# A change to a kernel

A Trainium2 kernel in Tile. Each change is traced through the code before it is run; then its result is given, and at the end why.

## The inputs

From the reference program:

~~~python
D_MODEL = 2048
BATCH = 1
SEQ = 512
DEPTH = 1
A_HEADS = 16
A_KV_HEADS = 4
A_HEAD_DIM = 64
A_GROUP = A_HEADS // A_KV_HEADS
WINDOW = 128
A_BLOCK = 128
A_Q_WIDTH = A_HEADS * A_HEAD_DIM
A_KV_WIDTH = A_KV_HEADS * A_HEAD_DIM
N_BUCKETS = 32
MAX_DISTANCE = 128
B_HEADS = 4
B_KEY_DIM = 128
B_VAL_DIM = 256
B_QK_WIDTH = B_HEADS * B_KEY_DIM
B_V_WIDTH = B_HEADS * B_VAL_DIM
B_GATE_RANK = 16
B_GATE_TAU = 16.0
B_CHUNK = 64
D_FF = -(-(8 * D_MODEL) // (3 * 256)) * 256
EPS = 1e-6
NEG_INF = -1e30
IN_SPLITS = (A_Q_WIDTH, A_KV_WIDTH, A_KV_WIDTH,
             B_QK_WIDTH, B_QK_WIDTH, B_V_WIDTH, B_GATE_RANK, B_V_WIDTH,
             D_MODEL, D_MODEL)
IN_WIDTH = sum(IN_SPLITS)
kernel_name = "hybrid_swa_sink_gla_gated_merge"
_drawn_inputs = setup_inputs
def setup_inputs(seed: int = 0) -> dict:
    key = jax.random.key(seed)
    ks = jax.random.split(key, 20)
    L = DEPTH
    def w(k, shape, fan_in):
        return jax.random.normal(k, shape, jnp.float32) * (fan_in ** -0.5)
    def gain(k, shape):
        return 1.0 + 0.02 * jax.random.normal(k, shape, jnp.float32)
    return {
        "x": jax.random.normal(ks[0], (BATCH, SEQ, D_MODEL), jnp.float32),
        "norm_mix_g": gain(ks[1], (L, D_MODEL)),
        "w_in": w(ks[2], (L, D_MODEL, IN_WIDTH), D_MODEL),
        "sinks": 0.5 * jax.random.normal(ks[3], (L, A_HEADS), jnp.float32),
        "rel_bias": 0.5 * jax.random.normal(ks[4], (N_BUCKETS, A_HEADS), jnp.float32),
        "w_gate_up": w(ks[5], (L, B_GATE_RANK, B_QK_WIDTH), B_GATE_RANK),
        "b_gate": 0.1 * jax.random.normal(ks[6], (L, B_QK_WIDTH), jnp.float32),
        "gla_norm_g": gain(ks[7], (L, B_VAL_DIM)),
        "w_proj_a": w(ks[8], (L, A_Q_WIDTH, D_MODEL), A_Q_WIDTH),
        "w_proj_b": w(ks[9], (L, B_V_WIDTH, D_MODEL), B_V_WIDTH),
        "w_out": w(ks[10], (L, D_MODEL, D_MODEL), D_MODEL),
        "norm_ffn_g": gain(ks[11], (L, D_MODEL)),
        "w_ffn_gate": w(ks[12], (L, D_MODEL, D_FF), D_MODEL),
        "w_ffn_up": w(ks[13], (L, D_MODEL, D_FF), D_MODEL),
        "w_ffn_down": w(ks[14], (L, D_FF, D_MODEL), D_FF),
        "norm_final_g": gain(ks[15], (D_MODEL,)),
    }
def setup_inputs(seed=0):
    import zlib
    import numpy as np
    out = dict(_drawn_inputs(seed))
    spreads = {}
    factors = {'norm_mix_g': 3.677,
     'sinks': 64.0,
     'b_gate': 3.666,
     'gla_norm_g': 8.0,
     'norm_ffn_g': 12.559,
     'norm_final_g': 7.537}
    for name, (base, spread) in spreads.items():
        noise = np.random.default_rng([zlib.crc32(name.encode()), seed]).standard_normal(out[name].shape)
        drawn = base * np.exp(spread * noise) if base else spread * noise
        out[name] = __import__('jax').numpy.asarray(drawn.astype(out[name].dtype))
    for name, factor in factors.items():
        out[name] = (out[name] * factor).astype(out[name].dtype)
    return out
~~~

## The kernel

This version passes the check below. Parts that the changes do not touch are left out, as marked.

~~~python
# ... lines 1 to 5 stand in the diff
from concourse import mybir
from concourse.masks import make_identity
from concourse._compat import with_exitstack
F32 = mybir.dt.float32
F32R = mybir.dt.float32r
U8 = mybir.dt.uint8
AF = mybir.ActivationFunctionType
ALU = mybir.AluOpType
AX = mybir.AxisListType
P = 128
D = 2048
T = 512
KD = D // P
NT = T // P
A_HEADS, A_KV, HD = 16, 4, 64
WINDOW = 128
N_BUCKETS, MAX_DISTANCE = 32, 128
B_HEADS, DK, DV, CHUNK = 4, 128, 256, 64
NCH = T // CHUNK
RANK = 16
TAU = 16.0
FF = 5632
NB = FF // T
EPS = 1e-6
NEG_INF = -1e30
QA0 = 0
KA0 = QA0 + A_HEADS * HD
VA0 = KA0 + A_KV * HD
QB0 = VA0 + A_KV * HD
KB0 = QB0 + B_HEADS * DK
VB0 = KB0 + B_HEADS * DK
GL0 = VB0 + B_HEADS * DV
OG0 = GL0 + RANK
# ... lines 39 to 45 stand in the diff
    outside = np.full((A_HEADS, TLEN), NEG_INF, np.float32)
    for t in range(TLEN):
        dist = 255 - t
        if 0 <= dist < WINDOW:
            if dist < max_exact:
                bucket = dist
            else:
                bucket = max_exact + int(
                    math.log(dist / max_exact)
                    / math.log(MAX_DISTANCE / max_exact)
                    * (N_BUCKETS - max_exact)
                )
                bucket = min(bucket, N_BUCKETS - 1)
            onehot[bucket, t] = 1.0
# ... lines 60 to 94 stand in the diff
    DRAM = bass.MemoryType.DRAM
    const = ctx.enter_context(tc.tile_pool(name="const", bufs=1))
    wpool = ctx.enter_context(tc.tile_pool(name="wpool", bufs=2))
    tpool = ctx.enter_context(tc.tile_pool(name="tpool", bufs=N_SLOTS))
    small = ctx.enter_context(tc.tile_pool(name="small", bufs=4))
    psm = ctx.enter_context(tc.tile_pool(name="psm", bufs=4, space=PSUM))
    psa = ctx.enter_context(tc.tile_pool(name="psa", bufs=4, space=PSUM))
    dram = ctx.enter_context(tc.tile_pool(name="dram", bufs=1, space=DRAM))
    def slot(name, dtype=F32):
        return tpool.tile([P, T], dtype, tag="t", name=name)
    def mm_bank(name):
# ... lines 106 to 154 stand in the diff
        nc.vector.tensor_scalar(
            out=ms, in0=ssq, scalar1=1.0 / n, scalar2=EPS, op0=ALU.mult, op1=ALU.add
        )
# ... lines 158 to 175 stand in the diff
                rhs=ones[:, 0:1],
# ... lines 177 to 244 stand in the diff
    nc.sync.dma_start(rbt, rel_bias)
    outm = slot("outm")
    nc.sync.dma_start(outm[0:A_HEADS, 0:TLEN], outside)
    ps_rb = aux_bank("ps_rb")
    nc.tensor.matmul(
        ps_rb[0:A_HEADS, 0:TLEN], lhsT=rbt, rhs=oh[0:N_BUCKETS, 0:TLEN], start=True, stop=True
    )
    by_dist = slot("by_dist")
    nc.vector.tensor_tensor(
        out=by_dist[0:A_HEADS, 0:TLEN],
# ... lines 255 to 263 left out
    for m in range(2):
        kf = slot(f"kf_{m}")
        nc.vector.tensor_tensor(out=kf, in0=kv_banks[m], in1=rb1, op=ALU.mult)
        for half in range(2):
            g = 2 * m + half
            rows = slice(half * HD, (half + 1) * HD)
# ... lines 270 to 278 left out
    for m in range(2):
        vf = slot(f"vf_{m}")
        nc.vector.tensor_tensor(out=vf, in0=kv_banks[2 + m], in1=rb1, op=ALU.mult)
        bank = aux_bank(f"ps_v_{m}")
# ... lines 283 to 286 left out
        for n in range(NT):
            src = bank[:, n * P : (n + 1) * P].rearrange("p (g d) -> p g d", g=2)
            hi = vst[n][:, 2 * m : 2 * m + 2, 0, :]
            nc.scalar.copy(hi, src)
            nc.vector.tensor_tensor(
                out=vst[n][:, 2 * m : 2 * m + 2, 1, :],
                in0=src,
                in1=hi.bitcast(F32),
# ... lines 295 to 301 stand in the diff
        mx = small.tile([P, 4], F32, tag="mx", name=f"mx_{g}_{n}")
        den = small.tile([P, 4], F32, tag="den", name=f"den_{g}_{n}")
        ss = []
        for hp in range(2):
            ps = aux_bank(f"ps_s_{g}_{n}_{hp}").rearrange("p (h k) -> p h k", h=2)
            for hh in range(2):
                q = qs[2 * hp + hh][:, n * P : (n + 1) * P]
                nc.tensor.matmul(ps[:, hh, 0:nk], lhsT=q, rhs=kh[g][:, keys], start=True, stop=False)
                nc.tensor.matmul(ps[:, hh, 0:nk], lhsT=q, rhs=kl[g][:, keys], start=False, stop=True)
# ... lines 311 to 324 left out
        nc.scalar.activation(es, es, AF.Exp)
        for h in range(4):
            s = ss[h // 2][:, h % 2, 0:nk]
            nc.scalar.activation(
                s, s, AF.Exp, bias=nmx[:, h : h + 1], accum_out=den[:, h : h + 1]
            )
        rden = small.tile([P, 4], F32, tag="rden", name=f"rden_{g}_{n}")
        nc.vector.tensor_tensor(out=den, in0=den, in1=es, op=ALU.add)
        nc.vector.reciprocal(rden, den)
# ... lines 334 to 339 stand in the diff
            for h in range(4):
                nc.tensor.transpose(
                    out=bank[:, h * P : (h + 1) * P],
                    in_=ss[h // 2][:, h % 2, kb * P : (kb + 1) * P],
                    identity=ident,
                )
            ph = slot(f"ph_{g}_{n}_{kb}", F32R)
            pl = slot(f"pl_{g}_{n}_{kb}", F32R)
            split(ph, pl, bank)
            pTs.append((ph, pl))
        po = aux_bank(f"ps_o_{g}_{n}")
        for i, (ph, pl) in enumerate(pTs):
            v = vst[n - len(pTs) + 1 + i][:, g, :, :].rearrange("p s d -> p (s d)")
            nc.tensor.matmul(po, lhsT=v, rhs=ph, start=(i == 0), stop=False)
            nc.tensor.matmul(po, lhsT=v, rhs=pl, start=False, stop=(i == len(pTs) - 1))
        part = slot(f"part_{g}_{n}")
        nc.scalar.copy(part[0:HD], po[HD:P])
        for h in range(4):
            nc.vector.tensor_tensor(
                out=oA[2 * g + h // 2][(h % 2) * HD : (h % 2 + 1) * HD, n * P : (n + 1) * P],
                in0=po[0:HD, h * P : (h + 1) * P],
# ... lines 361 to 366 stand in the diff
            b = slot(f"bias_{g}_{hp}").rearrange("p (h k) -> p h k", h=2)
            h0 = 4 * g + 2 * hp
            src = bass.AP(
                bias_d.tensor,
                bias_d.offset + h0 * P * TLEN + (P - 1),
                [[TLEN - 1, P], [P * TLEN, 2], [1, 2 * P]],
# ... lines 373 to 379 stand in the diff
            nc.vector.tensor_tensor(out=qf, in0=banks[m], in1=rb1, op=ALU.mult)
            for half in range(2):
                rows = slice(half * HD, (half + 1) * HD)
                other = slice((1 - half) * HD, (2 - half) * HD)
                q = slot(f"q_{g}_{m}_{half}", F32R)
                nc.scalar.activation(q[rows], qf[rows], AF.Copy, scale=HD**-0.5)
                nc.vector.scalar_tensor_tensor(
                    out=q[other],
                    in0=qf[rows],
                    scalar=HD**-0.5,
                    in1=q[rows].bitcast(F32),
                    op0=ALU.mult,
                    op1=ALU.subtract,
# ... lines 393 to 469 stand in the diff
        az = slot(f"az_{h}")
        nc.scalar.activation(az, ps_z, AF.Abs, bias=bcol)
        nc.scalar.activation(az, az, AF.Exp, scale=-1.0)
        nc.scalar.activation(az, az, AF.Ln, bias=1.0)
        lg = slot(f"lg_{h}")
        nc.vector.tensor_scalar(
            out=lg, in0=ps_z, scalar1=bcol, scalar2=0.0, op0=ALU.add, op1=ALU.min
        )
        nc.vector.tensor_tensor(out=lg, in0=lg, in1=az, op=ALU.subtract)
        b = slot(f"b_{h}")
# ... lines 480 to 564 stand in the diff
            s2 = slot(f"obsq_{h}_{m}")
            nc.scalar.activation(s2, o, AF.Square)
            if sq is None:
# ... lines 568 to 594 stand in the diff
            hs.append(slot(f"{name}h_{i}", F32R))
# ... lines 596 to 639 stand in the diff
                in0=hT,
                scalar=gcol,
                in1=zh[m].bitcast(F32),
                op0=ALU.mult,
                op1=ALU.subtract,
            )
            if m == 0:
                nc.scalar.activation(hsq, hT, AF.Square)
            else:
# ... lines 649 to 681 stand in the diff
                fh.append(slot(f"fh_{blk}_{pair}_{m}", F32R))
# ... lines 683 to 761 stand in the diff
~~~

## The check

Each version is built for the chip and then run in the instruction-level simulator with its race detector on. The run must end, and the outputs must be finite and agree with the reference within bounds. A version can fail by a data race, a semaphore race, a deadlock, NaN or inf, wrong values, a read of memory that it has not written, or a refusal by the build. The simulator fills memory that was never written with NaN and refuses most reads of bytes that still belong to an earlier tile. Tile gives a tile its slot at its first write; tiles of one tag take their slots in the order in which the code first writes them, while other ready work may be reordered; a deadlock over slots is found when the kernel is built.

## Change 1, to the kernel above

~~~diff
--- before.py
+++ after.py
@@ -1,5 +1,6 @@
 import math
 from contextlib import ExitStack
+from functools import partial
 import numpy as np
 import concourse.bass as bass
 import concourse.tile as tile
@@ -39,7 +40,8 @@
 GA0 = OG0 + B_HEADS * DV
 GB0 = GA0 + D
 TLEN = 383
-N_SLOTS = 70
+N_SLOTS = 69
+CW = 2048
 def shape_constants():
     max_exact = N_BUCKETS // 2
     onehot = np.zeros((N_BUCKETS, TLEN), np.float32)
@@ -60,35 +62,68 @@
             outside[:, t] = 0.0
     s = np.arange(P)[:, None]
     c = np.arange(T)[None, :] % P
-    causal = ((s // CHUNK == c // CHUNK) & (s <= c)).astype(np.float32)
+    seen = ((s // CHUNK == c // CHUNK) & (s <= c)) | (s // CHUNK < c // CHUNK)
     carry = np.ones((P, T), np.float32)
     carry[:, ::CHUNK] = 0.0
-    return {"onehot": onehot, "outside": outside, "causal": causal, "carry": carry}
+    return {"onehot": onehot, "outside": outside, "seen": seen.astype(np.float32), "carry": carry}
+def weight_pieces(w_in, w_proj_a, w_proj_b, w_out, w_ffn_gate, w_ffn_up, w_ffn_down):
+    pieces = []
+    def cut(w, r0, c0, nk, cols):
+        block = w[r0 : r0 + nk * P, c0 : c0 + cols].reshape(nk, P, cols)
+        pieces.append(block.transpose(1, 0, 2).reshape(P, CW))
+    def pair(w, c0):
+        for r0 in range(0, w.shape[0], 8 * P):
+            cut(w, r0, c0, 8, 2 * P)
+    def wide(w, c0):
+        for r0 in range(0, w.shape[0], T):
+            cut(w, r0, c0, 4, T)
+    wide(w_in, KA0)
+    for g in range(A_KV):
+        pair(w_in, QA0 + g * 2 * P)
+    for c in range(2):
+        wide(w_in, VB0 + c * T)
+        pair(w_in, QB0 + c * 2 * P)
+        pair(w_in, KB0 + c * 2 * P)
+        for h in (2 * c, 2 * c + 1):
+            pair(w_in, OG0 + h * DV)
+    for gate, w in ((GA0, w_proj_a), (GB0, w_proj_b)):
+        for m0 in range(0, KD, 2):
+            pair(w_in, gate + m0 * P)
+            pair(w, m0 * P)
+    for m0 in range(0, KD, 2):
+        pair(w_out, m0 * P)
+    def up(blk):
+        for c0 in (blk * T, blk * T + 2 * P):
+            pair(w_ffn_gate, c0)
+            pair(w_ffn_up, c0)
+    up(0)
+    for blk in range(NB):
+        if blk + 1 < NB:
+            up(blk + 1)
+        for _ in range(2 if blk == NB - 1 else 1):
+            for dq in range(4):
+                cut(w_ffn_down, blk * T, dq * T, 4, T)
+    return np.stack(pieces)
 @with_exitstack
 def hybrid_layer(
     ctx: ExitStack,
     tc: tile.TileContext,
-    x: bass.AP,
-    norm_mix_g: bass.AP,
-    w_in: bass.AP,
+    xT: bass.AP,
+    g_mix: bass.AP,
+    pieces: bass.AP,
+    w_low: bass.AP,
     sinks: bass.AP,
     rel_bias: bass.AP,
     w_gate_up: bass.AP,
     b_gate: bass.AP,
     gla_norm_g: bass.AP,
-    w_proj_a: bass.AP,
-    w_proj_b: bass.AP,
-    w_out: bass.AP,
-    norm_ffn_g: bass.AP,
-    w_ffn_gate: bass.AP,
-    w_ffn_up: bass.AP,
-    w_ffn_down: bass.AP,
-    norm_final_g: bass.AP,
+    g_ffn: bass.AP,
+    g_final: bass.AP,
     onehot: bass.AP,
     outside: bass.AP,
-    causal: bass.AP,
+    seen: bass.AP,
     carry: bass.AP,
-    out: bass.AP,
+    outT: bass.AP,
 ):
     nc = tc.nc
     PSUM = bass.MemoryType.PSUM
@@ -106,49 +141,59 @@
         return psm.tile([P, T], F32, tag="mm", name=name)
     def aux_bank(name):
         return psa.tile([P, T], F32, tag="aux", name=name)
+    def const_from(src, name):
+        t = const.tile(list(src.shape), F32, name=name)
+        nc.sync.dma_start(t, src)
+        return t
+    g_mix_sb = const_from(g_mix, "g_mix_sb")
     ident = const.tile([P, P], F32, name="ident")
     make_identity(nc, ident)
     ones = const.tile([P, P], F32, name="ones")
     nc.vector.memset(ones, 1.0)
     halves = const.tile([P, 4], F32, name="halves")
     nc.vector.memset(halves, -0.5)
-    g_mix = const.tile([P, KD], F32, name="g_mix")
-    with nc.allow_non_contiguous_dma(reason="a gain per partition"):
-        nc.sync.dma_start(g_mix, norm_mix_g[0].rearrange("(k p) -> p k", p=P))
+    mA_d = dram.tile([KD, P, T], F32, name="mA_d")
+    bias_d = dram.tile([A_HEADS, P, TLEN], F32, name="bias_d")
     def split(dst_hi, dst_lo, src):
         nc.scalar.copy(dst_hi, src)
         nc.vector.tensor_tensor(out=dst_lo, in0=src, in1=dst_hi.bitcast(F32), op=ALU.subtract)
-    def load_w(src, ko, cols, name):
-        wf = wpool.tile([P, ko, cols], F32, tag="wf", name=f"wf_{name}")
-        nc.sync.dma_start(wf, src.rearrange("(k p) c -> p k c", p=P))
-        wh = wpool.tile([P, ko, cols], F32R, tag="wh", name=f"wh_{name}")
-        wl = wpool.tile([P, ko, cols], F32R, tag="wl", name=f"wl_{name}")
-        split(wh, wl, wf)
-        return wh, wl
+    n_pieces = pieces.shape[0]
+    ahead = []
+    def load_piece(i):
+        wf = wpool.tile([P, CW], F32, tag="wf", name=f"wf_{i}")
+        wh = wpool.tile([P, CW], F32R, tag="wh", name=f"wh_{i}")
+        wl = wpool.tile([P, CW], F32R, tag="wl", name=f"wl_{i}")
+        if i:
+            nc.sync.dma_start(wf, pieces[i])
+            split(wh, wl, wf)
+        ahead.append((wf, wh, wl))
+    taken = [0]
+    side = []
+    pace = [4]
+    def next_piece(cols):
+        i = taken[0]
+        taken[0] += 1
+        if i + 1 < n_pieces:
+            load_piece(i + 1)
+        _, wh, wl = ahead[i]
+        for _ in range(pace[0]):
+            if side:
+                side.pop(0)()
+        return (t.rearrange("p (k c) -> p k c", c=cols) for t in (wh, wl))
     def mm3(ps, ah, al, bh, bl, first, last):
         nc.tensor.matmul(ps, lhsT=ah, rhs=bh, start=first, stop=False)
         nc.tensor.matmul(ps, lhsT=ah, rhs=bl, start=False, stop=False)
         nc.tensor.matmul(ps, lhsT=al, rhs=bh, start=False, stop=last)
-    def project(w, col, rows, rh, rl, name, width=2):
-        nk = rows // P
-        per = 2048 // (P * width)
-        banks = [mm_bank(f"ps_{name}_{m}") for m in range(width)]
-        for k0 in range(0, nk, per):
-            wh, wl = load_w(
-                w[k0 * P : (k0 + per) * P, col : col + P * width], per, P * width, f"{name}_{k0}"
-            )
-            for m in range(width):
-                for j in range(per):
+    def project(rh, rl, name):
+        nk = len(rh)
+        banks = [mm_bank(f"ps_{name}_{m}") for m in range(2)]
+        for k0 in range(0, nk, 8):
+            wh, wl = next_piece(2 * P)
+            for m in range(2):
+                cols = slice(m * P, (m + 1) * P)
+                for j in range(8):
                     k = k0 + j
-                    mm3(
-                        banks[m],
-                        wh[:, j, m * P : (m + 1) * P],
-                        wl[:, j, m * P : (m + 1) * P],
-                        rh[k],
-                        rl[k],
-                        k == 0,
-                        k == nk - 1,
-                    )
+                    mm3(banks[m], wh[:, j, cols], wl[:, j, cols], rh[k], rl[k], k == 0, k == nk - 1)
         return banks
     def inv_rms(ssq, n, name, cols=4):
         ms = small.tile([P, cols], F32, tag="ms", name=f"ms_{name}")
@@ -158,18 +203,18 @@
         r = small.tile([P, cols], F32, tag="rstd", name=f"rstd_{name}")
         nc.gpsimd.tensor_tensor(out=r, in0=ms, in1=halves[:, :cols], op=ALU.pow)
         return r
-    def across(r, name):
+    def across(r, name, cols=4):
         bank = aux_bank(f"ps_b_{name}")
-        for tt in range(NT):
+        for tt in range(cols):
             diag = small.tile([P, P], F32, tag="diag", name=f"diag_{name}_{tt}")
             nc.vector.tensor_scalar_mul(diag, ident, r[:, tt : tt + 1])
             nc.tensor.matmul(
                 bank[:, tt * P : (tt + 1) * P], lhsT=ones, rhs=diag, start=True, stop=True
             )
         return bank
-    def token_sums(sq, name):
+    def token_sums(sq, name, cols=4):
         bank = aux_bank(f"ps_s_{name}")
-        for tt in range(NT):
+        for tt in range(cols):
             nc.tensor.matmul(
                 bank[:, tt : tt + 1],
                 lhsT=sq[:, tt * P : (tt + 1) * P],
@@ -177,68 +222,54 @@
                 start=True,
                 stop=True,
             )
-        return bank[:, 0:NT]
-    xT_d = dram.tile([KD, P, T], F32, name="xT_d")
-    mA_d = dram.tile([KD, P, T], F32, name="mA_d")
-    h_d = dram.tile([T, D], F32, name="h_d")
-    bias_d = dram.tile([A_HEADS, P, TLEN], F32, name="bias_d")
-    uh = [None] * KD
-    ul = [None] * KD
-    ssq = const.tile([P, NT, NT], F32, name="ssq")
+        return bank[:, 0:cols]
+    uh, ul = [], []
+    ssq = const.tile([P, T], F32, name="ssq")
     kv_banks = [mm_bank(f"ps_kv_{m}") for m in range(4)]
+    load_piece(0)
     for c in range(4):
-        xa = []
-        for tt in range(NT):
-            xt = slot(f"x_{c}_{tt}")
-            nc.sync.dma_start(xt, x[0, tt * P : (tt + 1) * P, c * T : (c + 1) * T])
-            xa.append(xt)
-        wh, wl = load_w(w_in[0, c * T : (c + 1) * T, KA0 : KA0 + T], 4, T, f"kv_{c}")
+        if c:
+            wh, wl = next_piece(T)
         for j in range(4):
             k = 4 * c + j
-            bank = aux_bank(f"ps_x_{k}")
-            for tt in range(NT):
-                nc.tensor.transpose(
-                    out=bank[:, tt * P : (tt + 1) * P],
-                    in_=xa[tt][:, j * P : (j + 1) * P],
-                    identity=ident,
-                )
-            uh[k] = slot(f"uh_{k}", F32R)
-            ul[k] = slot(f"ul_{k}", F32R)
-            nc.scalar.activation(uh[k], bank, AF.Copy, scale=g_mix[:, k : k + 1])
+            xt = slot(f"x_{k}")
+            nc.sync.dma_start(xt, xT[k])
+            if c == 0:
+                piece = slice(j * T, (j + 1) * T)
+                wf0, wh0, wl0 = (t[:, piece] for t in ahead[0])
+                nc.sync.dma_start(wf0, pieces[0][:, piece])
+                split(wh0, wl0, wf0)
+            uh.append(slot(f"uh_{k}", F32R))
+            ul.append(slot(f"ul_{k}", F32R))
+            gcol = g_mix_sb[:, k : k + 1]
+            nc.scalar.activation(uh[k], xt, AF.Copy, scale=gcol)
             nc.vector.scalar_tensor_tensor(
                 out=ul[k],
-                in0=bank,
-                scalar=g_mix[:, k : k + 1],
+                in0=xt,
+                scalar=gcol,
                 in1=uh[k].bitcast(F32),
                 op0=ALU.mult,
                 op1=ALU.subtract,
             )
-            xT = slot(f"xT_{k}")
-            nc.scalar.copy(xT, bank)
-            nc.sync.dma_start(xT_d[k], xT)
-        for tt in range(NT):
-            sq = slot(f"xsq_{c}_{tt}")
-            nc.scalar.activation(sq, xa[tt], AF.Square, accum_out=ssq[:, tt, c : c + 1])
+            if k == 0:
+                nc.scalar.activation(ssq, xt, AF.Square)
+            else:
+                sq = slot(f"xsq_{k}")
+                nc.scalar.activation(sq, xt, AF.Square)
+                nc.vector.tensor_tensor(out=ssq, in0=ssq, in1=sq, op=ALU.add)
+        if c == 0:
+            wh, wl = next_piece(T)
         for j in range(4):
             k = 4 * c + j
             for m in range(4):
-                mm3(
-                    kv_banks[m],
-                    wh[:, j, m * P : (m + 1) * P],
-                    wl[:, j, m * P : (m + 1) * P],
-                    uh[k],
-                    ul[k],
-                    k == 0,
-                    k == KD - 1,
-                )
-    ssum = small.tile([P, NT], F32, tag="ssum", name="ssum")
-    nc.vector.tensor_reduce(out=ssum, in_=ssq, axis=AX.X, op=ALU.add)
+                cols = slice(m * P, (m + 1) * P)
+                mm3(kv_banks[m], wh[:, j, cols], wl[:, j, cols], uh[k], ul[k], k == 0, k == KD - 1)
     rstd1 = const.tile([P, NT], F32, name="rstd1")
-    nc.vector.tensor_copy(rstd1, inv_rms(ssum, D, "mix"))
+    nc.vector.tensor_copy(rstd1, inv_rms(token_sums(ssq, "mix"), D, "mix"))
     rb1 = const.tile([P, T], F32, name="rb1")
     nc.vector.tensor_copy(rb1, across(rstd1, "mix"))
     sink_b = const.tile([P, A_HEADS], F32, name="sink_b")
-    nc.sync.dma_start(sink_b, sinks[0:1, :].to_broadcast([P, A_HEADS]))
+    nc.sync.dma_start(sink_b, sinks.to_broadcast([P, A_HEADS]))
     oh = slot("oh")
     nc.sync.dma_start(oh[0:N_BUCKETS, 0:TLEN], onehot)
     rbt = small.tile([N_BUCKETS, A_HEADS], F32, tag="rbt", name="rbt", bufs=1)
@@ -295,7 +326,7 @@
                 op=ALU.subtract,
             )
     oA = [slot(f"oA_{j}") for j in range(A_HEADS // 2)]
-    def attention_block(g, n, qs, bias):
+    def attention_weights(g, n, qs, bias, held):
         lo = 0 if n else P
         keys = slice((n - 1) * P if n else 0, (n + 1) * P)
         nk = 2 * P - lo
@@ -334,6 +365,10 @@
         for h in range(4):
             s = ss[h // 2][:, h % 2, 0:nk]
             nc.vector.tensor_scalar_mul(s, s, rden[:, h : h + 1])
+        held[g, n] = ss
+    def attention_values(g, n, held):
+        ss = held.pop((g, n))
+        nk = 2 * P if n else P
         pTs = []
         for kb in range(nk // P):
             bank = aux_bank(f"ps_pT_{g}_{n}_{kb}")
@@ -361,6 +396,7 @@
                 in1=part[0:HD, h * P : (h + 1) * P],
                 op=ALU.add,
             )
+    held = {}
     for g in range(A_KV):
         bias = []
         for hp in range(2):
@@ -373,7 +409,7 @@
             )
             nc.sync.dma_start(b, src)
             bias.append(b)
-        banks = project(w_in[0], QA0 + g * 4 * HD, D, uh, ul, f"qa{g}")
+        banks = project(uh, ul, f"qa{g}")
         qs = []
         for m in range(2):
             qf = slot(f"qf_{g}_{m}")
@@ -393,77 +429,67 @@
                 )
                 qs.append(q)
         for n in range(NT):
-            attention_block(g, n, qs, bias)
-    carry_sb = const.tile([P, T], F32, name="carry_sb")
-    nc.sync.dma_start(carry_sb, carry)
-    causal_sb = const.tile([P, T], U8, name="causal_sb")
-    causal_f = slot("causal_f")
-    nc.sync.dma_start(causal_f, causal)
-    nc.vector.tensor_copy(causal_sb, causal_f)
-    bg = const.tile([P, B_HEADS], F32, name="bg")
-    gla_g = const.tile([P, 2], F32, name="gla_g")
-    with nc.allow_non_contiguous_dma(reason="a value per partition"):
-        nc.sync.dma_start(bg, b_gate[0].rearrange("(h p) -> p h", p=P))
-        nc.sync.dma_start(gla_g, gla_norm_g[0].rearrange("(v p) -> p v", p=P))
+            side.append(partial(attention_weights, g, n, qs, bias, held))
+            if n:
+                side.append(partial(attention_values, g, n - 1, held))
+        side.append(partial(attention_values, g, NT - 1, held))
+    carry_sb = const_from(carry, "carry_sb")
+    seen_sb = const.tile([P, T], U8, name="seen_sb")
+    seen_f = slot("seen_f")
+    nc.sync.dma_start(seen_f, seen)
+    nc.vector.tensor_copy(seen_sb, seen_f)
+    bg = const_from(b_gate, "bg")
+    gla_g = const_from(gla_norm_g, "gla_g")
     wgu = const.tile([2 * RANK, B_HEADS * DK], F32, name="wgu")
-    nc.sync.dma_start(wgu[0:RANK], w_gate_up[0])
-    nc.sync.dma_start(wgu[RANK : 2 * RANK], w_gate_up[0])
+    nc.sync.dma_start(wgu[0:RANK], w_gate_up)
+    nc.sync.dma_start(wgu[RANK : 2 * RANK], w_gate_up)
     wg = small.tile([P, KD, RANK], F32, tag="wg", name="wg", bufs=1)
-    nc.sync.dma_start(wg, w_in[0, :, GL0 : GL0 + RANK].rearrange("(k p) c -> p k c", p=P))
-    wgs = wpool.tile([P, KD, P], F32R, tag="wh", name="wgs")
-    nc.gpsimd.memset(wgs.bitcast(F32), 0.0)
-    nc.scalar.copy(wgs[:, :, 0:RANK], wg)
-    nc.vector.tensor_tensor(
-        out=wgs[:, :, RANK : 2 * RANK],
-        in0=wg,
-        in1=wgs[:, :, 0:RANK].bitcast(F32),
-        op=ALU.subtract,
-    )
-    ps_gl = mm_bank("ps_gl")
-    for k in range(KD):
-        nc.tensor.matmul(ps_gl, lhsT=wgs[:, k, :], rhs=uh[k], start=(k == 0), stop=False)
-        nc.tensor.matmul(ps_gl, lhsT=wgs[:, k, :], rhs=ul[k], start=False, stop=(k == KD - 1))
+    nc.sync.dma_start(wg, w_low)
     glow = const.tile([2 * RANK, T], F32, name="glow")
-    nc.vector.tensor_tensor(out=glow, in0=ps_gl[0 : 2 * RANK], in1=rb1[0 : 2 * RANK], op=ALU.mult)
+    def low_rank():
+        wgs = wpool.tile([P, KD, P], F32R, tag="wh", name="wgs")
+        nc.gpsimd.memset(wgs.bitcast(F32), 0.0)
+        nc.scalar.copy(wgs[:, :, 0:RANK], wg)
+        nc.vector.tensor_tensor(
+            out=wgs[:, :, RANK : 2 * RANK],
+            in0=wg,
+            in1=wgs[:, :, 0:RANK].bitcast(F32),
+            op=ALU.subtract,
+        )
+        ps_gl = mm_bank("ps_gl")
+        for k in range(KD):
+            nc.tensor.matmul(ps_gl, lhsT=wgs[:, k, :], rhs=uh[k], start=(k == 0), stop=False)
+            nc.tensor.matmul(ps_gl, lhsT=wgs[:, k, :], rhs=ul[k], start=False, stop=(k == KD - 1))
+        nc.vector.tensor_tensor(
+            out=glow, in0=ps_gl[0 : 2 * RANK], in1=rb1[0 : 2 * RANK], op=ALU.mult
+        )
     def gla_values(c):
         banks = [mm_bank(f"ps_vb_{c}_{tt}") for tt in range(NT)]
-        for q in range(4):
-            col = VB0 + c * T
-            wh, wl = load_w(w_in[0, q * T : (q + 1) * T, col : col + T], 4, T, f"vb{c}_{q}")
+        for k0 in range(0, KD, 4):
+            wh, wl = next_piece(T)
             for j in range(4):
-                k = 4 * q + j
+                k = k0 + j
                 for tt in range(NT):
-                    mm3(
-                        banks[tt],
-                        uh[k][:, tt * P : (tt + 1) * P],
-                        ul[k][:, tt * P : (tt + 1) * P],
-                        wh[:, j, :],
-                        wl[:, j, :],
-                        k == 0,
-                        k == KD - 1,
-                    )
+                    cols = slice(tt * P, (tt + 1) * P)
+                    mm3(banks[tt], uh[k][:, cols], ul[k][:, cols], wh[:, j, :], wl[:, j, :], k == 0, k == KD - 1)
         vs = []
         for tt in range(NT):
             v = slot(f"vb_{c}_{tt}")
             nc.scalar.activation(v, banks[tt], AF.Copy, scale=rstd1[:, tt : tt + 1])
             vs.append(v)
         return vs
-    oB = []
-    def gla_head(h, qbank, kbank, obanks, vs):
-        q = slot(f"qb_{h}")
-        nc.vector.tensor_tensor(out=q, in0=qbank, in1=rb1, op=ALU.mult)
-        k = slot(f"kb_{h}")
-        nc.vector.tensor_tensor(out=k, in0=kbank, in1=rb1, op=ALU.mult)
-        og = []
-        for m in range(2):
-            o = slot(f"og_{h}_{m}")
-            nc.vector.tensor_tensor(out=o, in0=obanks[m], in1=rb1, op=ALU.mult)
-            e = slot(f"oge_{h}_{m}")
-            nc.scalar.activation(e, o, AF.Exp, scale=-1.0)
-            nc.vector.tensor_scalar_add(e, e, 1.0)
-            nc.vector.reciprocal(e, e)
-            nc.vector.tensor_tensor(out=o, in0=o, in1=e, op=ALU.mult)
-            og.append(o)
+    def scaled(banks, name):
+        got = []
+        for m, bank in enumerate(banks):
+            t = slot(f"{name}_{m}")
+            nc.vector.tensor_tensor(out=t, in0=bank, in1=rb1, op=ALU.mult)
+            got.append(t)
+        return got
+    oB = [None] * (2 * B_HEADS)
+    pairs = [slice(p * P, (p + 1) * P) for p in range(NT)]
+    def chunked(t):
+        return t.rearrange("p (n c) -> p n c", c=CHUNK)
+    def gla_gate(h, q, k, st):
         ps_z = aux_bank(f"ps_z_{h}")
         nc.tensor.matmul(ps_z, lhsT=wgu[:, h * DK : (h + 1) * DK], rhs=glow, start=True, stop=True)
         bcol = bg[:, h : h + 1]
@@ -480,85 +506,112 @@
         nc.vector.tensor_tensor_scan(
             out=b, data0=carry_sb, data1=lg, initial=0.0, op0=ALU.mult, op1=ALU.add
         )
-        bv = b.rearrange("p (n c) -> p n c", c=CHUNK)
-        rest = slot(f"rest_{h}")
+        bv = chunked(b)
+        ks = slot(f"ks_{h}")
         nc.vector.tensor_tensor(
-            out=rest.rearrange("p (n c) -> p n c", c=CHUNK),
+            out=chunked(ks),
             in0=bv[:, :, CHUNK - 1 : CHUNK].to_broadcast([P, NCH, CHUNK]),
             in1=bv,
             op=ALU.subtract,
         )
         decay = small.tile([P, NCH], F32, tag="decay", name=f"decay_{h}")
         nc.scalar.activation(decay, bv[:, :, CHUNK - 1], AF.Exp, scale=1.0 / TAU)
+        dv = decay.rearrange("p (n c) -> p n c", c=2)
+        into = small.tile([P, NT, 2], F32, tag="into", name=f"into_{h}")
+        outof = small.tile([P, NT, 2], F32, tag="outof", name=f"outof_{h}")
+        whole = small.tile([P, NT], F32, tag="whole", name=f"whole_{h}")
+        nc.gpsimd.memset(into, 1.0)
+        nc.gpsimd.memset(outof, 1.0)
+        nc.vector.tensor_copy(into[:, :, 1], dv[:, :, 0])
+        nc.vector.tensor_copy(outof[:, :, 0], dv[:, :, 1])
+        nc.vector.tensor_tensor(out=whole, in0=dv[:, :, 0], in1=dv[:, :, 1], op=ALU.mult)
         eb = slot(f"eb_{h}")
         nc.scalar.activation(eb, b, AF.Exp, scale=1.0 / TAU)
         nc.scalar.activation(b, b, AF.Exp, scale=-1.0 / TAU)
-        nc.scalar.activation(rest, rest, AF.Exp, scale=1.0 / TAU)
+        nc.scalar.activation(ks, ks, AF.Exp, scale=1.0 / TAU)
         nc.vector.scalar_tensor_tensor(
             out=q, in0=q, scalar=DK**-0.5, in1=eb, op0=ALU.mult, op1=ALU.mult
         )
         nc.vector.tensor_tensor(out=b, in0=b, in1=k, op=ALU.mult)
-        nc.vector.tensor_tensor(out=rest, in0=rest, in1=k, op=ALU.mult)
-        ps_k = aux_bank(f"ps_ks_{h}")
-        for tt in range(NT):
-            cols = slice(tt * P, (tt + 1) * P)
-            nc.tensor.transpose(out=ps_k[:, cols], in_=rest[:, cols], identity=ident)
-        ks = slot(f"ks_{h}")
-        nc.scalar.copy(ks, ps_k)
+        nc.vector.tensor_tensor(out=ks, in0=ks, in1=k, op=ALU.mult)
+        q2, ks2 = eb, lg
+        for to, of, by in ((q2, q, into), (ks2, ks, outof)):
+            nc.vector.tensor_tensor(
+                out=chunked(to),
+                in0=chunked(of),
+                in1=by.rearrange("p a (b o) -> p (a b) o", o=1).to_broadcast([P, NCH, CHUNK]),
+                op=ALU.mult,
+            )
+        st.update(q=q, kd=b, ks=ks, q2=q2, ks2=ks2, whole=whole)
+    def gla_scores(h, st):
         ps_t = aux_bank(f"ps_att_{h}")
-        for tt in range(NT):
-            cols = slice(tt * P, (tt + 1) * P)
-            nc.tensor.matmul(ps_t[:, cols], lhsT=b[:, cols], rhs=q[:, cols], start=True, stop=True)
+        for cols in pairs:
+            nc.tensor.matmul(
+                ps_t[:, cols], lhsT=st["kd"][:, cols], rhs=st["q"][:, cols], start=True, stop=True
+            )
+        for p in range(NT):
+            first = slice(p * P, p * P + CHUNK)
+            second = slice(p * P + CHUNK, (p + 1) * P)
+            nc.tensor.matmul(
+                ps_t[0:CHUNK, second],
+                lhsT=st["ks"][:, first],
+                rhs=st["q"][:, second],
+                start=True,
+                stop=True,
+            )
         att = slot(f"att_{h}")
         nc.gpsimd.memset(att, 0.0)
-        nc.vector.copy_predicated(att, causal_sb, ps_t)
-        vcol = (h % 2) * DV
+        nc.vector.copy_predicated(att, seen_sb, ps_t)
+        ps_k = aux_bank(f"ps_ks_{h}")
+        for cols in pairs:
+            nc.tensor.transpose(out=ps_k[:, cols], in_=st["ks2"][:, cols], identity=ident)
+        ksT = slot(f"ksT_{h}")
+        nc.scalar.copy(ksT, ps_k)
+        st.update(att=att, ksT=ksT)
+    def gla_states(h, vs, st):
+        vcol = slice((h % 2) * DV, (h % 2 + 1) * DV)
         states = [None]
-        for n in range(NCH - 1):
-            rows = slice((n % 2) * CHUNK, (n % 2 + 1) * CHUNK)
-            cols = slice((n // 2) * P, (n // 2 + 1) * P)
-            if n % 2 == 0:
-                ps_d = aux_bank(f"ps_d_{h}_{n}")
-                st = slot(f"st_{h}_{n}")
-            half = slice((n % 2) * DV, (n % 2 + 1) * DV)
+        two = [slot(f"st_{h}_{i}") for i in range(2)]
+        for p in range(NT - 1):
+            ps_d = aux_bank(f"ps_d_{h}_{p}")
             nc.tensor.matmul(
-                ps_d[:, half],
-                lhsT=ks[rows, cols],
-                rhs=vs[n // 2][rows, vcol : vcol + DV],
-                start=True,
-                stop=True,
-            )
-            if n == 0:
-                nc.vector.tensor_copy(st[:, half], ps_d[:, half])
+                ps_d[:, 0:DV], lhsT=st["ksT"][:, pairs[p]], rhs=vs[p][:, vcol], start=True, stop=True
+            )
+            s = two[p // 2][:, (p % 2) * DV : (p % 2 + 1) * DV]
+            if p == 0:
+                nc.scalar.copy(s, ps_d[:, 0:DV])
             else:
                 nc.vector.scalar_tensor_tensor(
-                    out=st[:, half],
-                    in0=states[n],
-                    scalar=decay[:, n : n + 1],
-                    in1=ps_d[:, half],
+                    out=s,
+                    in0=states[p],
+                    scalar=st["whole"][:, p : p + 1],
+                    in1=ps_d[:, 0:DV],
                     op0=ALU.mult,
                     op1=ALU.add,
                 )
-            states.append(st[:, half])
-        os_, sq = [], None
+            states.append(s)
+        st["states"] = states
+    def gla_outputs(h, vs, st):
+        sq = None
+        st["o"] = []
         for m in range(2):
             po = aux_bank(f"ps_ob_{h}_{m}")
-            vm = slice(vcol + m * P, vcol + (m + 1) * P)
-            for tt in range(NT):
-                cols = slice(tt * P, (tt + 1) * P)
+            vm = slice((h % 2) * DV + m * P, (h % 2) * DV + (m + 1) * P)
+            for p, cols in enumerate(pairs):
                 nc.tensor.matmul(
-                    po[:, cols], lhsT=vs[tt][:, vm], rhs=att[:, cols], start=True, stop=False
+                    po[:, cols],
+                    lhsT=vs[p][:, vm],
+                    rhs=st["att"][:, cols],
+                    start=True,
+                    stop=(p == 0),
                 )
-                for n in (2 * tt, 2 * tt + 1):
-                    if n == 0:
-                        continue
-                    cc = slice(n * CHUNK, (n + 1) * CHUNK)
+                if p:
                     nc.tensor.matmul(
-                        po[:, cc],
-                        lhsT=states[n][:, m * P : (m + 1) * P],
-                        rhs=q[:, cc],
+                        po[:, cols],
+                        lhsT=st["states"][p][:, m * P : (m + 1) * P],
+                        rhs=st["q2"][:, cols],
                         start=False,
-                        stop=(n % 2 == 1),
+                        stop=True,
                     )
             o = slot(f"ob_{h}_{m}")
             nc.scalar.copy(o, po)
@@ -568,27 +621,39 @@
                 sq = s2
             else:
                 nc.vector.tensor_tensor(out=sq, in0=sq, in1=s2, op=ALU.add)
-            os_.append(o)
-        r = inv_rms(token_sums(sq, f"ob{h}"), DV, f"ob{h}")
-        rb = across(r, f"ob{h}")
+            st["o"].append(o)
+        st["r"] = inv_rms(token_sums(sq, f"ob{h}"), DV, f"ob{h}")
+    def gla_normed(h, st, og):
+        rb = across(st["r"], f"ob{h}")
         for m in range(2):
+            o = st["o"][m]
             nc.vector.scalar_tensor_tensor(
-                out=os_[m],
-                in0=os_[m],
-                scalar=gla_g[:, m : m + 1],
-                in1=rb,
-                op0=ALU.mult,
-                op1=ALU.mult,
-            )
-            nc.vector.tensor_tensor(out=os_[m], in0=os_[m], in1=og[m], op=ALU.mult)
-            oB.append(os_[m])
+                out=o, in0=o, scalar=gla_g[:, m : m + 1], in1=rb, op0=ALU.mult, op1=ALU.mult
+            )
+            nc.vector.tensor_tensor(out=o, in0=o, in1=og[m], op=ALU.mult)
+            oB[2 * h + m] = o
+    def swish(o, name):
+        e = slot(f"e_{name}")
+        nc.scalar.activation(e, o, AF.Exp, scale=-1.0)
+        nc.vector.tensor_scalar_add(e, e, 1.0)
+        nc.vector.reciprocal(e, e)
+        nc.vector.tensor_tensor(out=o, in0=o, in1=e, op=ALU.mult)
+    side.append(low_rank)
     for c in range(2):
         vs = gla_values(c)
-        for h in (2 * c, 2 * c + 1):
-            (qbank,) = project(w_in[0], QB0 + h * DK, D, uh, ul, f"qb{h}", width=1)
-            (kbank,) = project(w_in[0], KB0 + h * DK, D, uh, ul, f"kb{h}", width=1)
-            obanks = project(w_in[0], OG0 + h * DV, D, uh, ul, f"og{h}")
-            gla_head(h, qbank, kbank, obanks, vs)
+        qb = scaled(project(uh, ul, f"qb{c}"), f"qb{c}")
+        kb = scaled(project(uh, ul, f"kb{c}"), f"kb{c}")
+        for i in range(2):
+            h = 2 * c + i
+            st = {}
+            side.append(partial(gla_gate, h, qb[i], kb[i], st))
+            side.append(partial(gla_scores, h, st))
+            side.append(partial(gla_states, h, vs, st))
+            side.append(partial(gla_outputs, h, vs, st))
+            og = scaled(project(uh, ul, f"og{h}"), f"og{h}")
+            for m in range(2):
+                side.append(partial(swish, og[m], f"og{h}_{m}"))
+            side.append(partial(gla_normed, h, st, og))
     def halves_of(tiles, name):
         hs, ls = [], []
         for i, t in enumerate(tiles):
@@ -596,44 +661,45 @@
             ls.append(slot(f"{name}l_{i}", F32R))
             split(hs[i], ls[i], t)
         return hs, ls
-    def gated(col, wp, yh, yl, m0, name):
-        gates = []
-        for m, bank in enumerate(project(w_in[0], col + m0 * P, D, uh, ul, f"g{name}{m0}")):
-            s = slot(f"sg{name}_{m0 + m}")
-            nc.vector.tensor_tensor(out=s, in0=bank, in1=rb1, op=ALU.mult)
+    def gated(yh, yl, m0, name):
+        gates = scaled(project(uh, ul, f"g{name}{m0}"), f"sg{name}{m0}")
+        for s in gates:
             nc.scalar.activation(s, s, AF.Sigmoid)
-            gates.append(s)
-        banks = project(wp, m0 * P, len(yh) * P, yh, yl, f"p{name}{m0}")
+        banks = project(yh, yl, f"p{name}{m0}")
         for s, bank in zip(gates, banks):
             nc.vector.tensor_tensor(out=s, in0=bank, in1=s, op=ALU.mult)
         return gates
+    while any(getattr(f, "func", None) in (attention_weights, attention_values) for f in side):
+        side.pop(0)()
     oAh, oAl = halves_of(oA, "oA")
     for m0 in range(0, KD, 2):
-        for m, y in enumerate(gated(GA0, w_proj_a[0], oAh, oAl, m0, "a")):
+        for m, y in enumerate(gated(oAh, oAl, m0, "a")):
             nc.sync.dma_start(mA_d[m0 + m], y)
+    while side:
+        side.pop(0)()
     oBh, oBl = halves_of(oB, "oB")
     merged = []
     for m0 in range(0, KD, 2):
-        for m, y in enumerate(gated(GB0, w_proj_b[0], oBh, oBl, m0, "b")):
+        for m, y in enumerate(gated(oBh, oBl, m0, "b")):
             ya = slot(f"ya_{m0 + m}")
             nc.sync.dma_start(ya, mA_d[m0 + m])
             nc.vector.tensor_tensor(out=y, in0=y, in1=ya, op=ALU.add)
             merged.append(y)
     mh, ml = halves_of(merged, "mg")
-    g_ffn = const.tile([P, KD], F32, name="g_ffn")
-    with nc.allow_non_contiguous_dma(reason="a gain per partition"):
-        nc.sync.dma_start(g_ffn, norm_ffn_g[0].rearrange("(k p) -> p k", p=P))
+    g_ffn_sb = const_from(g_ffn, "g_ffn_sb")
+    h_d = dram.tile([KD, P, T], F32, name="h_d")
     zh, zl = [], []
     hsq = const.tile([P, T], F32, name="hsq")
     for m0 in range(0, KD, 2):
-        for i, bank in enumerate(project(w_out[0], m0 * P, D, mh, ml, f"wo{m0}")):
+        for i, bank in enumerate(project(mh, ml, f"wo{m0}")):
             m = m0 + i
             hT = slot(f"hT_{m}")
-            nc.sync.dma_start(hT, xT_d[m])
+            nc.sync.dma_start(hT, xT[m])
             nc.vector.tensor_tensor(out=hT, in0=bank, in1=hT, op=ALU.add)
+            nc.sync.dma_start(h_d[m], hT)
             zh.append(slot(f"zh_{m}", F32R))
             zl.append(slot(f"zl_{m}", F32R))
-            gcol = g_ffn[:, m : m + 1]
+            gcol = g_ffn_sb[:, m : m + 1]
             nc.scalar.activation(zh[m], hT, AF.Copy, scale=gcol)
             nc.vector.scalar_tensor_tensor(
                 out=zl[m],
@@ -649,33 +715,25 @@
                 s2 = slot(f"hsq_{m}")
                 nc.scalar.activation(s2, hT, AF.Square)
                 nc.vector.tensor_tensor(out=hsq, in0=hsq, in1=s2, op=ALU.add)
-            bank2 = aux_bank(f"ps_h_{m}")
-            for tt in range(NT):
-                cols = slice(tt * P, (tt + 1) * P)
-                nc.tensor.transpose(out=bank2[:, cols], in_=hT[:, cols], identity=ident)
-            ht = slot(f"ht_{m}")
-            nc.scalar.copy(ht, bank2)
-            nc.sync.dma_start(
-                h_d[:, m * P : (m + 1) * P].rearrange("(t p) d -> p t d", p=P),
-                ht.rearrange("p (t d) -> p t d", t=NT),
-            )
     rb2 = const.tile([P, T], F32, name="rb2")
-    nc.vector.tensor_copy(rb2, across(inv_rms(token_sums(hsq, "ffn"), D, "ffn"), "ffn"))
-    acc = [[None] * 4 for _ in range(NT)]
-    ssq3 = const.tile([P, NT, 4], F32, name="ssq3")
+    def second_norm():
+        nc.vector.tensor_copy(rb2, across(inv_rms(token_sums(hsq, "ffn"), D, "ffn"), "ffn"))
+    acc = [None] * KD
     def ffn_up(blk):
         fh, fl = [], []
         for pair in range(2):
-            col = blk * T + pair * 2 * P
             gs = []
-            for m, bank in enumerate(project(w_ffn_gate[0], col, D, zh, zl, f"fg{blk}_{pair}")):
+            banks = project(zh, zl, f"fg{blk}_{pair}")
+            if blk == 0 and pair == 0:
+                second_norm()
+            for m, bank in enumerate(banks):
                 g = slot(f"g_{blk}_{pair}_{m}")
                 nc.vector.tensor_tensor(out=g, in0=bank, in1=rb2, op=ALU.mult)
                 s = slot(f"gs_{blk}_{pair}_{m}")
                 nc.scalar.activation(s, g, AF.Sigmoid)
                 nc.vector.tensor_tensor(out=g, in0=g, in1=s, op=ALU.mult)
                 gs.append(g)
-            for m, bank in enumerate(project(w_ffn_up[0], col, D, zh, zl, f"fu{blk}_{pair}")):
+            for m, bank in enumerate(project(zh, zl, f"fu{blk}_{pair}")):
                 u = slot(f"u_{blk}_{pair}_{m}")
                 nc.vector.tensor_tensor(out=u, in0=bank, in1=rb2, op=ALU.mult)
                 nc.vector.tensor_tensor(out=u, in0=u, in1=gs[m], op=ALU.mult)
@@ -683,79 +741,93 @@
                 fl.append(slot(f"fl_{blk}_{pair}_{m}", F32R))
                 split(fh[-1], fl[-1], u)
         return fh, fl
-    def ffn_down(blk, fh, fl):
+    def ffn_down(blk, fh, fl, cols, done=None):
         for dq in range(4):
-            wh, wl = load_w(
-                w_ffn_down[0, blk * T : (blk + 1) * T, dq * T : (dq + 1) * T], 4, T, f"fd{blk}_{dq}"
-            )
-            for tt in range(NT):
-                cols = slice(tt * P, (tt + 1) * P)
-                bank = mm_bank(f"ps_fd_{blk}_{dq}_{tt}")
+            wh, wl = next_piece(T)
+            for i in range(4):
+                m = 4 * dq + i
+                bank = mm_bank(f"ps_fd_{blk}_{m}_{cols.start}")
+                ws = slice(i * P, (i + 1) * P)
                 for j in range(4):
-                    mm3(bank, fh[j][:, cols], fl[j][:, cols], wh[:, j, :], wl[:, j, :], j == 0, j == 3)
+                    mm3(bank[:, cols], wh[:, j, ws], wl[:, j, ws], fh[j][:, cols], fl[j][:, cols], j == 0, j == 3)
                 if blk == 0:
-                    a = slot(f"acc_{tt}_{dq}")
-                    nc.sync.dma_start(a, h_d[tt * P : (tt + 1) * P, dq * T : (dq + 1) * T])
-                    acc[tt][dq] = a
-                a = acc[tt][dq]
-                nc.vector.tensor_tensor(out=a, in0=bank, in1=a, op=ALU.add)
-                if blk == NB - 1:
-                    sq = slot(f"osq_{tt}_{dq}")
-                    nc.scalar.activation(sq, a, AF.Square, accum_out=ssq3[:, tt, dq : dq + 1])
+                    acc[m] = slot(f"acc_{m}")
+                    nc.sync.dma_start(acc[m], h_d[m])
+                a = acc[m][:, cols]
+                nc.vector.tensor_tensor(out=a, in0=bank[:, cols], in1=a, op=ALU.add)
+                if done is not None:
+                    done(m, a)
     ff = ffn_up(0)
-    for blk in range(NB):
-        nxt = ffn_up(blk + 1) if blk + 1 < NB else None
-        ffn_down(blk, *ff)
+    for blk in range(NB - 1):
+        nxt = ffn_up(blk + 1)
+        ffn_down(blk, *ff, slice(0, T))
         ff = nxt
-    g_fin = []
-    for dq in range(4):
-        g = slot(f"g_fin_{dq}")
-        nc.sync.dma_start(
-            g, norm_final_g.rearrange("(o d) -> o d", o=1)[:, dq * T : (dq + 1) * T].to_broadcast([P, T])
-        )
-        g_fin.append(g)
-    for tt in range(NT):
-        s3 = small.tile([P, 1], F32, tag="s3", name=f"s3_{tt}")
-        nc.vector.tensor_reduce(out=s3, in_=ssq3[:, tt, :], axis=AX.X, op=ALU.add)
-        r = inv_rms(s3, D, f"fin{tt}", cols=1)
-        for dq in range(4):
-            a = acc[tt][dq]
+    g_final_sb = const_from(g_final, "g_final_sb")
+    HT = T // 2
+    for half in range(2):
+        cols = slice(half * HT, (half + 1) * HT)
+        sums = slot(f"osum_{half}")[:, 0:HT]
+        def squared(m, a):
+            if m == 0:
+                nc.scalar.activation(sums, a, AF.Square)
+            else:
+                s2 = slot(f"osq_{half}_{m}")[:, 0:HT]
+                nc.scalar.activation(s2, a, AF.Square)
+                nc.vector.tensor_tensor(out=sums, in0=sums, in1=s2, op=ALU.add)
+        ffn_down(NB - 1, *ff, cols, done=squared)
+        r = inv_rms(token_sums(sums, f"fin{half}", 2), D, f"fin{half}", 2)
+        rb3 = across(r, f"fin{half}", 2)
+        for m in range(KD):
+            a = acc[m][:, cols]
             nc.vector.scalar_tensor_tensor(
-                out=a, in0=a, scalar=r, in1=g_fin[dq], op0=ALU.mult, op1=ALU.mult
-            )
-            nc.sync.dma_start(out[0, tt * P : (tt + 1) * P, dq * T : (dq + 1) * T], a)
-_INS = [
-    "x",
-    "norm_mix_g",
-    "w_in",
-    "sinks",
-    "rel_bias",
-    "w_gate_up",
-    "b_gate",
-    "gla_norm_g",
-    "w_proj_a",
-    "w_proj_b",
-    "w_out",
-    "norm_ffn_g",
-    "w_ffn_gate",
-    "w_ffn_up",
-    "w_ffn_down",
-    "norm_final_g",
-]
+                out=a,
+                in0=a,
+                scalar=g_final_sb[:, m : m + 1],
+                in1=rb3[:, 0:HT],
+                op0=ALU.mult,
+                op1=ALU.mult,
+            )
+            nc.sync.dma_start(outT[m][:, cols], a)
 def kernel(**inputs):
     import concourse.bacc as bacc
     from concourse.bass_utils import run_bass_kernel_spmd
+    a = {n: np.asarray(v) for n, v in inputs.items()}
+    def by_partition(v):
+        return np.ascontiguousarray(v.reshape(-1, P).T)
     nc = bacc.Bacc("TRN2", target_bir_lowering=False, num_devices=1)
-    given = {n: np.ascontiguousarray(inputs[n]) for n in _INS}
+    w_in = a["w_in"][0]
+    given = {
+        "xT": np.ascontiguousarray(a["x"][0].T).reshape(KD, P, T),
+        "g_mix": by_partition(a["norm_mix_g"][0]),
+        "pieces": weight_pieces(
+            w_in,
+            a["w_proj_a"][0],
+            a["w_proj_b"][0],
+            a["w_out"][0],
+            a["w_ffn_gate"][0],
+            a["w_ffn_up"][0],
+            a["w_ffn_down"][0],
+        ),
+        "w_low": np.ascontiguousarray(
+            w_in[:, GL0 : GL0 + RANK].reshape(KD, P, RANK).transpose(1, 0, 2)
+        ),
+        "sinks": np.ascontiguousarray(a["sinks"][0:1]),
+        "rel_bias": np.ascontiguousarray(a["rel_bias"]),
+        "w_gate_up": np.ascontiguousarray(a["w_gate_up"][0]),
+        "b_gate": by_partition(a["b_gate"][0]),
+        "gla_norm_g": by_partition(a["gla_norm_g"][0]),
+        "g_ffn": by_partition(a["norm_ffn_g"][0]),
+        "g_final": by_partition(a["norm_final_g"]),
+    }
     given.update(shape_constants())
     arrays, args = {}, []
-    for n, a in given.items():
-        arrays[f"in_{n}_dram"] = a
+    for n, v in given.items():
+        arrays[f"in_{n}_dram"] = v
         args.append(
-            nc.dram_tensor(f"in_{n}_dram", a.shape, mybir.dt.from_np(a.dtype), kind="ExternalInput").ap()
+            nc.dram_tensor(f"in_{n}_dram", v.shape, mybir.dt.from_np(v.dtype), kind="ExternalInput").ap()
         )
-    args.append(nc.dram_tensor("out_0_dram", (1, T, D), F32, kind="ExternalOutput").ap())
+    args.append(nc.dram_tensor("out_0_dram", (KD, P, T), F32, kind="ExternalOutput").ap())
     with tile.TileContext(nc) as tc:
         hybrid_layer(tc, *args)
     r = run_bass_kernel_spmd(nc, [arrays], core_ids=[0])
-    return r.results[0]["out_0_dram"]
+    return np.ascontiguousarray(r.results[0]["out_0_dram"].reshape(D, T).T).reshape(1, T, D)
~~~

### Trace

1. Hunks in order.
- Header: `N_SLOTS` 70→69, `CW = 2048`.
- Constants: mask `causal` becomes `seen`; `weight_pieces` packs weights on the host.
- Signature: new DRAM operands.
- Helpers: `const_from`, `load_piece`/`next_piece` (tags wf/wh/wl, 2 buffers each), queue `side`, 2-bank `project`.
- Norms: `cols` argument in `across` and `token_sums`.
- Input phase: `xT` loaded directly, `ssq` now [P,T].
- Attention: split into weights and values, deferred.
- GLA: `low_rank`, gate, scores, states, outputs and normed become queued functions, with 128-token pairs.
- Merge and FFN: `h_d` in [KD,P,T]; down projection transposed, last block in two halves.
- Host: argument list and final transpose.

2. Does the piece order match consumption? `wide(w_in, KA0)` gives 4, matching four kv calls. Each query group cuts 2, and `project(uh, ul, ...)` with 16 tiles calls twice. Per c: 4 + 2 + 2 + 2·2 = 12, matching `gla_values`, qb, kb and two og. Gated: 2 for the gate and 1 for the 1024-row projection, and `len(rh)` is 8. `w_out` is 8·2. FFN: `up(0)`, then `up(blk+1)` before down, the last block's down twice; the code runs `range(NB - 1)` and then two halves. For down, `cut` packs 4 row blocks of 512 columns, `wh[:, j, ws]` is [128,128], and m = 4·dq + i. They agree.

3. Is piece 0 read unwritten? `load_piece(0)` skips its DMA, but c == 0 writes `pieces[0][:, piece]` and splits quarters j = 0..3, 512 columns each, before `next_piece(T)` returns it. All 2048 columns are covered.

4. Does `wgs` deadlock on tag wh? It is a third tile on two buffers. Side counts: each group adds 4 weights and 4 values, 8 in all; two calls at pace 4 drain them. After g=3 there are 8, and `low_rank` is the ninth. `gla_values(0)` pops 4 at k0=0, 4 at k0=4, and `low_rank` at k0=8, after wh_{i+1} is written. `wgs` must wait for wh_i, whose matmuls appear later in the code.

5. Those matmuls write `ps_vb_0_*`, already first written at k0=0, so they need no new bank. `ps_gl` is the fifth mm tile and waits for the value copies after k0=12. That trip needs only wh_{i+1}, already loaded; wh_{i+2} queues behind `wgs` but nothing on this chain needs it. The chain is piece i, `wgs` slot, piece i+1, copies to `vb`, `ps_gl`, release. It is acyclic since ready work may be reordered. Had the pop fallen at k0=0, the bank order would have closed a cycle; it does not.

6. t slots during attention: uh/ul 32, kh/kl 8, vst 4 (their allocation is left out, counted as slots), oA 8, which is 52. Biases of two groups 4, qs 4: 60. Scores of two blocks 4 (allocation left out, taken as two each): 64. In values, ph/pl for kb=0 add 2: 66. The kb=1 transposes finish the old scores before the next ph/pl, so 66 again. That is within 69. New qs are written only after both calls emptied the queue.

7. t slots later. GLA, head 3: 32 + 8 + 6 + vb 4 = 50, with q, kd, ks, eb, lg, att, ksT, two states, o and squares below 15 at once. Second merge: 32 + 16 (oB halves) + 16 merged + ya about 2 = 66. Output projection: mh/ml 32 + zh/zl 32 + hT + square = 66. FFN at blk ≥ 1: zh/zl 32 + acc 16 + ff 8 + earlier new pair 4 = 60; the worst trip adds about 6, giving 66. None exceeds 69.

8. SBUF bytes: t 69·2048 = 141312; weights 3·2·8192 = 49152; sum 190464. Constants: six full rows that remain (rb1, carry, wgu, glow, hsq, rb2) 12288, ssq 2048, ident and ones 1024, seen 512, rest about 400: 16272. Small: diag 2048, wg 1024, about eleven small tags at 128, rbt 64: 4544. Total 211280 against about 212,800 (the Trainium skill's SBUF page: about 208 KiB usable). It fits by about 1.5 KB, small tags in omitted lines permitting.

9. Do `const_from` tiles share one slot, since the local variable is always `t`? Each call passes a distinct `name=name`, which replaces the inferred variable name. If the tag still came from `t`, carry and bg would contend for one slot; the printed lines do not settle this fully, so a residue remains.

10. GLA algebra: kd·q covers the same chunk; the second matmul overwrites `ps_t[0:CHUNK, second]` with ks·q, k·exp(b_end−b_s)·q·exp(b_c), correct across chunks. Its start=True clears bits only, and nothing there accumulates afterwards, as the PSUM page describes. `ks2` multiplies first-chunk keys by the second chunk's decay, `q2` second-chunk queries by the first's, and `whole` is the product; states[p+1] = states[p]·whole[p] + new. For p=0, `stop=(p == 0)` closes the group. `q2 = eb` is overwritten after its read into q, `ks2 = lg` after the scan. Correct.

11. Queue order: `low_rank` writes `glow` before any gate; `swish` precedes `gla_normed` for its head, and `oB` is filled before `halves_of(oB)` because `while side` drains first. Attention is drained before `halves_of(oA)`. `vs` and `st` are bound by `partial`.

12. Tail: `sums` and `half` are looked up late, but `squared` runs inside its own iteration. `token_sums(..., 2)` writes 2 columns, `across(..., 2)` writes 256, and `rb3[:, 0:HT]` reads 256. `bank[:, cols]` is written before it is read. The argument order matches the signature, ending in seen, carry, outT.

13. No certain fault emerged. The riskiest new access is `wgs` on the wh tag, closed by `ps_vb` banks being written since k0=0. The residue is naming in `const_from` and unseen slots. The version is expected to pass.

Verdict before the run: it passes the check (chance of passing: 80 in 100).

### Result

The version passed the check.

## Why change 1 passed

A near version deadlocked:

~~~text
DeadlockException: Deadlock detected!
Tile pl_1_0_0_1668 (needed by I-1670, InstTensorTensor from kernel.py::159) is waiting for a slot of tag 't' of pool 'tpool' (bufs=69); all of that tag's slots are held by bias_1_0_705, bias_1_1_707, bias_2_0_905, bias_2_1_907, bias_3_0_1088, bias_3_1_1090, kh_1_513, kh_2_521, kh_3_527, kl_1_514, kl_2_522, kl_3_528, oA_0_567, oA_1_568, ph_1_0_0_1667, q_1_0_0_891, q_1_0_1_894, q_1_1_0_899, q_1_1_1_902, q_2_0_0_1074, q_2_0_1_1077, q_2_1_0_1082, q_2_1_1_1085, q_3_0_0_1268, q_3_0_1_1271, q_3_1_0_1276, q_3_1_1_1279, s_1_1_0_1570, s_1_1_1_1578, uh_0_101, uh_10_312, uh_11_321, uh_12_384, uh_13_393, u [cut]
[cut]
~~~

From that version to this one:

~~~diff
--- before.py
+++ after.py
@@ -170,5 +170,6 @@
     taken = [0]
     side = []
-    def next_piece(cols, steps=1):
+    pace = [4]
+    def next_piece(cols):
         i = taken[0]
         taken[0] += 1
@@ -176,5 +177,5 @@
             load_piece(i + 1)
         _, wh, wl = ahead[i]
-        for _ in range(steps):
+        for _ in range(pace[0]):
             if side:
                 side.pop(0)()
~~~

The change defers attention: each group appends 4 `attention_weights` and 4 `attention_values` entries to `side`, and the entries keep that group's 2 bias and 4 `q` tiles in tag `t`. The easiest break is that tag's 69 slots. `pace = [4]` with `for _ in range(pace[0])` prevents it: `project(uh, ul, f"qa{g}")` calls `next_piece` twice, so 8 entries run, exactly one group, before the next group's `q` tiles are written. Only 4 bias and 4 `q` tiles are then live.

The near version popped one entry per call, as `steps=1`. Six entries ran during groups 1 to 3, four in `gla_values(0)`, and the eleventh, `attention_values(1, 0)`, at the next projection. Its `pl_1_0_0` is the tile in the message. The holders shown include 6 bias and 12 `q` tiles of groups 1 to 3, plus kh/kl 6, oA 2, ph 1 and s 2: 29. With 32 uh/ul that is 61; the other eight are cut off, likely 4 vst and 4 vb.

Group 1's bias and `q` tiles are released only by entries queued behind the waiting one. The rule comes from the message, which says every slot is held, and from the queue order in the code. A build deadlock yields no program.

On a chip. No chip run of this version is shown, and a pass in the simulator leaves that open.

The trace in hindsight. Step 6 decided it: "two calls at pace 4 drain them" (stated in step 4) becomes the slot bound there.

Step 6 is false in "oA 8, which is 52": `oA` tiles take slots at first write, two per group, and the near message lists only oA_0 and oA_1, with kh_0 already released. Recounted with the trace's own vst and score guesses, the attention peak is 60, not 66.

Step 13 named `wgs` as the riskiest access; the near run broke on tag `t` instead.

Steps 6 and 8 rest partly on left-out allocations, and step 7's "below 15" is an estimate. The pass settles step 9's doubt about `const_from` and step 8's space fit. The cycle for a pop at k0=0 in step 5 was not run.

To carry over. When work is deferred into a queue whose entries keep pool tiles alive, compare entries added with entries run per loop trip. Count the tiles held by the backlog against the tag's slots, from each tile's first write.
